# A change to a kernel

A Trainium2 kernel in raw Bass. Each change is traced through the code before it is run; then its result is given, and at the end why.

## The inputs

From the reference program:

~~~python
D_MODEL = 2048
BATCH = 1
SEQ = 256
DEPTH = 2
DEC_BATCH = 1
DEC_SEQ = 64
PAST_LEN = 512
CHUNK = 64
QBLOCK = 128
HEAD_DIM = 64
MIX_WIDTH = D_MODEL
GROUP_WIDTH = MIX_WIDTH // 4
A_HEADS = GROUP_WIDTH // HEAD_DIM
A_KV_HEADS = 2
A_WINDOW = 128
A_WIN_CHUNKS = A_WINDOW // CHUNK
B_HEADS = 4
B_QK_DIM = 64
B_V_DIM = GROUP_WIDTH // B_HEADS
C_HEADS = 8
C_Q_RANK = 384
C_KV_RANK = 128
C_NOPE = 64
C_ROPE = 32
C_V_DIM = GROUP_WIDTH // C_HEADS
ROPE_THETA = 10000.0
D_HEADS = 8
D_HEAD_DIM = GROUP_WIDTH // D_HEADS
D_FF = 4 * D_MODEL
PLE_DIM = 256
NORM_EPS = 1e-6
NEG = -1e30
IN_SPLITS = (A_HEADS * HEAD_DIM, A_KV_HEADS * HEAD_DIM, A_KV_HEADS * HEAD_DIM,
             B_HEADS * 2 * B_QK_DIM, B_HEADS * 2 * B_QK_DIM, B_HEADS * B_V_DIM,
             C_Q_RANK, C_KV_RANK, C_ROPE,
             D_HEADS * D_HEAD_DIM, D_HEADS * D_HEAD_DIM, D_HEADS * D_HEAD_DIM, D_HEADS)
IN_WIDTH = sum(IN_SPLITS)
kernel_name = 'hybrid_stream_encoder_step'
~~~

The reference program's inputs, by name, type and shape:

~~~text
x_prompt: float32 [1, 256, 2048]
x_sample: float32 [1, 64, 2048]
p_prompt: float32 [2, 1, 256, 256]
p_sample: float32 [2, 1, 64, 256]
cache_a_k: float32 [2, 1, 128, 2, 64]
cache_a_v: float32 [2, 1, 128, 2, 64]
cache_b_k: float32 [2, 1, 512, 4, 2, 64]
cache_b_v: float32 [2, 1, 512, 4, 128]
cache_c_kv: float32 [2, 1, 512, 128]
cache_c_krope: float32 [2, 1, 512, 32]
cache_d_k: float32 [2, 1, 512, 8, 64]
cache_d_v: float32 [2, 1, 512, 8, 64]
cache_d_logf: float32 [2, 1, 512, 8]
g_mix: float32 [2, 2048]
w_in: float32 [2, 2048, 4392]
a_gq: float32 [2, 64]
a_gk: float32 [2, 64]
a_sinks: float32 [2, 8]
b_gq: float32 [2, 64]
b_gk: float32 [2, 64]
b_lq1: float32 [2, 64]
b_lk1: float32 [2, 64]
b_lq2: float32 [2, 64]
b_lk2: float32 [2, 64]
b_gout: float32 [2, 128]
c_gcq: float32 [2, 384]
c_wq_up: float32 [2, 384, 768]
c_gckv: float32 [2, 128]
c_wkv_up: float32 [2, 128, 1024]
c_gqn: float32 [2, 64]
c_gkn: float32 [2, 64]
c_gqr: float32 [2, 32]
c_gkr: float32 [2, 32]
d_gq: float32 [2, 64]
d_gk: float32 [2, 64]
d_bf: float32 [2, 8]
w_out: float32 [2, 2048, 2048]
g_mlp: float32 [2, 2048]
w_up: float32 [2, 2048, 8192]
w_down: float32 [2, 8192, 2048]
g_ple: float32 [2, 2048]
w_ple: float32 [2, 256, 2048]
w_ple_gate: float32 [2, 2048, 2048]
~~~

## The kernel

This version passes the check below. Parts that the changes do not touch are left out, as marked.

~~~python
import concourse.bass as bass
from concourse import mybir
from contextlib import ExitStack
DM, SEQ, DSEQ, PAST, DEPTH = 2048, 256, 64, 512, 2
TOK = SEQ + DSEQ
CHUNK, WINDOW = 64, 128
HD = 64
ROPE, CQR, CKVR = 32, 384, 128
FF, PLE = 8192, 256
EPS = 1e-6
NEG = -1e30
KB = DM // 128
UK = 2
XW = 256 + 128
RING = 4
# ... lines 16 to 18 left out
KEYS = PAST + DSEQ
ALLK = KEYS + SEQ
T_ID, T_TRI, T_NDA, T_NDB, T_MC, T_MD, T_NDS, T_COS, T_SIN, T_END = (
    0, 128, 256, 512, 768, 896, 1024, 1600, 1648, 1696)
VECS = [("a_gq", HD), ("a_gk", HD), ("b_gq", HD), ("b_gk", HD), ("d_gq", HD), ("d_gk", HD), ("c_gcq", CQR),
# ... lines 24 to 30 left out
GROUPS = "AABBCCDD"
MAPS = 4
# ... lines 33 to 37 left out
def build(nc, I, O):
# ... lines 39 to 42 left out
    with ctx:
        f32r = mybir.dt.float32r
        top = [nc.sbuf_base + (-nc.sbuf_base) % 64]
        def sb(name, shape, dtype=f32, at=None):
            words = 1
            for n in shape[1:]:
                words *= n
            if at is None:
                at = top[0]
                top[0] += 4 * (words + (-words) % 8)
            return nc.alloc_sbuf_tensor_at(name, shape, dtype, offset=at)
        def sem(name):
            return ctx.enter_context(nc.semaphore(name))
        at = top[0]
# ... lines 57 to 59 left out
        hid = sb("hid", [128, KB, TOK])
        hhi = sb("hhi", [128, KB, TOK], f32r, early)
        early += 4 * KB * TOK // 2
        xw = sb("xw", [128, KB, XW], f32r, early)
        xv = sb("xv", [128, KB, 256], f32r, early + 4 * KB * XW)
# ... lines 65 to 67 left out
        ckvT = sb("ckvT", [128, ALLK])
        vtok5 = sb("vtok5", [128, 7, 256])
        assert top[0] <= early + 4 * KB * (XW + 256)
        top[0] = early + 4 * KB * (XW + 256)
        ysmp = sb("ysmp", [128, DM], at=early + 4 * KB * TOK // 2)
        kcache = sb("kcache", [128, 4, 256])
        wlo = sb("wlo", [128, RING, 1024], f32r, top[0] - 4 * RING * 1024)
        at = top[0]
        kT = sb("kT", [128, MAPS, ALLK])
        qT = sb("qT", [128, MAPS, TOK])
        vtok = sb("vtok", [128, 7, 256])
        prob = sb("prob", [128, 4, 960])
        probT = sb("probT", [128, 704])
# ... lines 81 to 86 stand in the diff
        at = top[0]
        whi = sb("whi", [128, RING, 1024], f32r)
        ahead = sb("ahead", [128, 3072], at=at)
        table = sb("table", [128, T_END])
        vec = sb("vec", [128, VW])
        gains = sb("gains", [128, 3, KB])
# ... lines 93 to 95 left out
        at = top[0]
        arena = sb("arena", [128, KB * TOK])
        hlo = sb("hlo", [128, KB, TOK], f32r, at)
        proj_d = arena[:, 0:3 * 1544].rearrange("p (t n) -> p t n", t=3)
        plout = arena[:, :].rearrange("p (b n) -> p b n", b=KB)
# ... lines 101 to 118 left out
        at = top[0]
# ... lines 120 to 130 left out
        ps = ctx.enter_context(nc.psum_tensor("ps", [128, 8, 512], f32))
# ... lines 132 to 142 left out
        unit_used = sem("unit_used")
        bank_full = sem("bank_full")
        half_free = sem("half_free")
# ... lines 146 to 148 left out
        gained = sem("gained")
# ... lines 150 to 155 left out
        lo_ready = sem("lo_ready")
# ... lines 157 to 190 left out
        out_copied = sem("out_copied")
        job_out = sem("job_out")
        oT_full = sem("oT_full")
# ... lines 194 to 199 stand in the diff
        ple_loaded = sem("ple_loaded")
        pleT_full = sem("pleT_full")
# ... lines 202 to 208 stand in the diff
        y_copied = sem("y_copied")
        y_copied_act = sem("y_copied_act")
        x_final = sem("x_final")
# ... lines 212 to 219 left out
        TAIL = UNITS - TAIL0
# ... lines 221 to 223 left out
        CHUNKS = 44
# ... lines 225 to 231 left out
        CHUNK_AT = {c[0]: c for cs in WIN.values() for c in cs}
# ... lines 233 to 250 left out
        STREAM = [(no, u) for no, u, t in pieces("A") if t == 0]
        N_UP = len(STREAM)
        N_WU = sum(c[1] for c in CHUNK_AT.values())
# ... lines 254 to 272 left out
        POS = {unit: i for i, unit in enumerate(STREAM)}
# ... lines 274 to 276 left out
        HL = N_WU + TAIL
# ... lines 278 to 290 left out
        STORE_AT = {g: USED[j, "PREP"] + RING for g, j in (("A", 0), ("B", 2), ("C", 4), ("D", 6))}
        SAVE_AT = N_UP
        BACK_AT = USED[3, "OT"] + RING
# ... lines 294 to 308 stand in the diff
        for j, g in enumerate(GROUPS):
            PREP[j] = [("q", m) for m in range(MAPS)]
            PREP[j] += [(k, m) for m in (range(1) if g == "A" else range(MAPS)) for k in ("kc", "kn")]
# ... lines 312 to 367 left out
        def y_target(q, t):
            if t == 2:
                return ysmp[0:DSEQ, q * 512:(q + 1) * 512]
            return hid[:, :, :].rearrange("p a b -> p (a b)")[:, t * DM + q * 512:t * DM + (q + 1) * 512]
# ... lines 372 to 382 left out
        def _(sp):
            def hold(s, value):
                sp.wait_ge(s, value)
                sp.sem_inc(sp_passed, 1)
            def load(l, q4, u, dst_cols, src, tail=False):
# ... lines 388 to 395 stand in the diff
                if len(src.shape) == 3:
                    dst = dst.rearrange("p (a n) -> p a n", a=src.shape[1])
                sp.dma_start(dst, src).then_inc(raw_loaded[s], 16)
            def chunk(l, q4, w, rows, cols, ncol, kb):
                for u in range(KB // kb):
                    src = w[l, bass.ds(rows + u * kb * 128, kb * 128), bass.ds(cols, ncol)]
                    load(l, q4, u, kb * ncol, src.rearrange("(a p) n -> p a n", p=128), True)
            def first_loads(l):
                sp.wait_ge(half_free, l * CHUNKS + 2)
# ... lines 405 to 413 stand in the diff
                g, hh = GROUPS[j], j % 2
                if j:
                    hold(prep_full, l * N_PREP + prep_no(j - 1, len(PREP[j - 1])))
                if g == "A":
                    sp.dma_start(kcache[:, 3, 0:HD], I["cache_a_k"][l, 0, :, hh, :]).then_inc(kc_loaded, 16)
                elif g in "BD":
                    src = (I["cache_b_k"][l, 0].rearrange("(t p) h c d -> p t (h c d)", p=128) if g == "B"
                           else I["cache_d_k"][l, 0].rearrange("(t p) h d -> p t (h d)", p=128))
                    sp.dma_start(kcache[:, :, :], src[:, :, hh * 256:(hh + 1) * 256]).then_inc(kc_loaded, 16)
                elif hh == 0:
                    sp.dma_start(kcache[:, :, 0:CKVR], I["cache_c_kv"][l, 0].rearrange("(t p) d -> p t d", p=128))\
                        .then_inc(kc_loaded, 16)
                    sp.dma_start(kcache[:, :, CKVR:CKVR + ROPE],
                                 I["cache_c_krope"][l, 0].rearrange("(t p) d -> p t d", p=128)).then_inc(kc_loaded, 16)
            def load_values(l, j):
# ... lines 429 to 433 left out
                if g == "A":
                    sp.dma_start(vtok[:, 3, 0:HD], I["cache_a_v"][l, 0, :, hh, :]).then_inc(vc_loaded, 16)
                elif g in "BD":
                    src = (I["cache_b_v"][l, 0].rearrange("(t p) h d -> p t (h d)", p=128) if g == "B"
                           else I["cache_d_v"][l, 0].rearrange("(t p) h d -> p t (h d)", p=128))
                    sp.dma_start(vtok[:, 0:4, :], src[:, :, hh * 256:(hh + 1) * 256]).then_inc(vc_loaded, 16)
            def store(g, dst, src):
                sp.dma_start(dst, src).then_inc(stored[g], 16)
            def store_pairs(l, g, pairs):
                sp.wait_ge(group_ready, l * 4 + "ABCD".index(g) + 1)
# ... lines 444 to 446 left out
            def store_group(l, g):
                if g == "A":
                    sp.wait_ge(group_ready, l * 4 + 1)
                    for out_p, out_s, cache, c in (("a_k_p", "a_k_s", "cache_a_k", 512), ("a_v_p", "a_v_s", "cache_a_v", 640)):
                        store(g, O[out_p][l, 0].rearrange("t h d -> t (h d)"), proj("A")[:, 1, c:c + 128])
                        store(g, O[out_s][l, 0, DSEQ:WINDOW].rearrange("t h d -> t (h d)"), proj("A")[0:DSEQ, 2, c:c + 128])
                        store(g, O[out_s][l, 0, 0:DSEQ].rearrange("t h d -> t (h d)"),
                              I[cache][l, 0, DSEQ:WINDOW].rearrange("t h d -> t (h d)"))
                elif g == "B":
# ... lines 456 to 459 left out
                elif g == "C":
                    store_pairs(l, g, [(O["c_kv_p"][l, 0], O["c_kv_s"][l, 0], CQR, CKVR),
                                       (O["c_krope_p"][l, 0], O["c_krope_s"][l, 0], 512, ROPE)])
                else:
                    store_pairs(l, g, [(O["d_k_p"][l, 0].rearrange("t h d -> t (h d)"),
                                        O["d_k_s"][l, 0].rearrange("t h d -> t (h d)"), 512, 512),
                                       (O["d_v_p"][l, 0].rearrange("t h d -> t (h d)"),
                                        O["d_v_s"][l, 0].rearrange("t h d -> t (h d)"), 1024, 512)])
# ... lines 468 to 475 stand in the diff
                    if i == BACK_AT + b:
                        if b == 0:
                            hold(job_out, l * 8 + 5)
                            hold(stored["B"], 16 * N_STORED["B"] * (l + 1))
                            sp.wait_ge(x_saved, 64 * (l + 1))
                        sp.dma_start(x[:, 4 * b:4 * b + 4, :], xsave[:, 4 * b:4 * b + 4, :]).then_inc(x_back[b], 16)
# ... lines 482 to 489 left out
            def load_gain(l):
                with nc.allow_non_contiguous_dma("feature-major gains"):
                    sp.dma_start(gains[:, 0, :], I["g_mix"][l, :].rearrange("(a p) -> p a", p=128)).then_inc(mix_loaded, 16)
            def load_embeddings(l):
                hold(job_out, l * 8 + 9)
                if l + 1 < DEPTH:
# ... lines 496 to 509 stand in the diff
                        src = (I["c_wq_up"][l, part * 128:(part + 1) * 128, hh * 384:(hh + 1) * 384] if part < 3
                               else I["c_wkv_up"][l, :, hh * 512:(hh + 1) * 512])
                        load(l, i // RING, i % RING, src.shape[1], src)
                        continue
                    if no in ("out0", "out1"):
                        (k0, k1), n = OUT_K[int(no[3])], 128 * OUT_UNIT[int(no[3])]
                        load(l, i // RING, i % RING, (k1 - k0) * n,
                             I["w_out"][l, k0 * 128:k1 * 128, u * n:(u + 1) * n].rearrange("(a p) n -> p a n", p=128))
                        continue
                    _, _, nk, ncol, c0 = CHUNK_AT[no]
                    first = {"A": W_A, "B": W_B, "C": W_C, "D": W_D}[GROUP_OF[no]]
                    cols, rows = (first + c0, ncol), (u * nk * 128, nk * 128)
                    src = I["w_in"][l, rows[0]:rows[0] + rows[1], cols[0]:cols[0] + cols[1]]
                    load(l, i // RING, i % RING, nk * cols[1], src.rearrange("(a p) n -> p a n", p=128))
                for c in range(4):
                    for u in range(2):
# ... lines 526 to 530 left out
                        load(l, (TAIL0 + n) // RING, n % RING, 1024,
                             I["w_out"][l, k * 128:(k + 2) * 128, 512 * c:512 * (c + 1)].rearrange("(a p) n -> p a n", p=128),
                             n >= RING)
                with sp.Fori(0, FG) as g:
                    with sp.Fori(0, 4) as c:
                        chunk(l, Q_MLP + 16 * g + 2 * c, I["w_up"], 0, DM * g + 512 * c, 512, 2)
                    with sp.Fori(0, 4) as c:
                        chunk(l, Q_MLP + 8 + 16 * g + 2 * c, I["w_down"], DM * g, 512 * c, 512, 2)
                for c in range(4):
                    load(l, Q_PLE, c, 1024, I["w_ple"][l, :, 512 * c:512 * (c + 1)].rearrange("(a p) n -> p a n", p=128),
                         True)
                with sp.Fori(0, 4) as c:
                    chunk(l, Q_PLE + 1 + 2 * c, I["w_ple_gate"], 0, 512 * c, 512, 2)
            for q in range(4):
                for t in range(3):
                    if q < 2:
                        sp.wait_ge(y_copied, 3 * q + t + 1)
                    elif q == 2:
                        sp.wait_ge(y_copied_act, t + 1)
                    elif t < 2:
                        sp.wait_ge(y_copied, 7 + t)
                    else:
# ... lines 553 to 560 stand in the diff
        def _(pool):
# ... lines 562 to 568 stand in the diff
            for l in range(DEPTH):
                def lower_in_place(n, cols):
                    s = n % RING
                    hold(hi_ready, l * HL + n + 1)
                    for c in range(0, cols, LO_COLS):
                        w = min(LO_COLS, cols - c)
                        last = nc.gpsimd.tensor_tensor(rlo[:, s, c:c + w], ring[:, s, c:c + w],
                                                       whi[:, s, c:c + w].bitcast(f32), ALU.subtract)
                    last.then_inc(lo_ready, 1)
                for n in range(N_WU):
                    _, _, nk, ncol, _ = CHUNK_AT[STREAM[n][0]]
                    lower_in_place(n, nk * ncol)
                hold(proj_copied, 3 * (l + 1) * N_WIN)
                nc.gpsimd.memset(cqT_pad, 0.0).then_inc(pad_cleared, 1)
                def lower_half(u4, s):
                    hold(hi_ready, l * HL + N_WU + RING * u4 + s + 1)
                    for c in range(0, 1024, LO_COLS):
                        last = nc.gpsimd.tensor_tensor(wlo[:, s, c:c + LO_COLS], ring[:, s, c:c + LO_COLS],
                                                       whi[:, s, c:c + LO_COLS].bitcast(f32), ALU.subtract)
                    last.then_inc(lo_ready, 1)
                hold(ext_ready, 4 * l + 4)
# ... lines 590 to 596 stand in the diff
        def _(pe):
            mm = nc.tensor.matmul
            def hold(s, value):
                pe.wait_ge(s, value)
                pe.sem_inc(pe_passed, 1)
# ... lines 602 to 604 left out
            def tail_unit(l, q4, u):
                hold(lo_ready, l * HL + N_WU + 4 * q4 + u + 1 - TAIL0)
                return [w[:, u % RING, :].rearrange("p (a n) -> p a n", a=UK) for w in (whi, wlo)]
            def product(out, w, k, m, x2, start, stop):
                (hi, lo), (xh, xl), cols = w, x2, slice(m * 128, (m + 1) * 128)
                mm(out, lo[:, k, cols], xh, start=start, stop=False)
                mm(out, hi[:, k, cols], xl, start=False, stop=False)
                return mm(out, hi[:, k, cols], xh, start=False, stop=stop)
            def gemm_chunk(l, q4, half, chunk_no, src, before_unit=None, before_last=None, units=KB // UK, first=0):
                nk = UK
                hold(half_free, l * CHUNKS + chunk_no + 1)
                for u in range(units):
                    w = tail_unit(l, q4, first + u)
# ... lines 618 to 627 left out
                    last.then_inc(unit_used, 1)
# ... lines 629 to 641 left out
            def transpose_y(q):
                for t in range(3):
                    if q == 0 and t == 0:
                        hold(half_free, DEPTH * CHUNKS + 1)
                    if 3 * q + t > 3:
                        hold(y_copied, 3 * q + t - 3)
                    n = 128 if t < 2 else DSEQ
                    for k in range(4):
                        last = tr(ps[0:n, y_bank(q, t), k * 128:(k + 1) * 128], x[:, q * 4 + k, t * 128:t * 128 + n])
                    last.then_inc(y_full, 1)
            def transpose_last_y():
                hold(y_copied, 6)
                for k in range(4):
                    hold(x_final, k + 1)
                    for t in range(3):
                        n = 128 if t < 2 else DSEQ
                        last = tr(ps[0:n, y_bank(3, t), k * 128:(k + 1) * 128], x[:, 12 + k, t * 128:t * 128 + n])
# ... lines 659 to 662 left out
                mm(ps[:, 4 * half + 3, 0:TOK], ones_r[:, :], acc_halves[:, 1, :], start=True, stop=False)
                mm(ps[:, 4 * half + 3, 0:TOK], ones_r[:, :], acc_halves[:, 0, :], start=False, stop=True).then_inc(rms_summed, 1)
            def w_in_piece(l, no, u, t):
# ... lines 666 to 672 stand in the diff
                    if no == 0:
                        hold(xsplit, l * KB + min(KB, (u + 1) * nk))
                hi, lo = (w[:, n % RING, 0:nk * ncol].rearrange("p (a n) -> p a n", a=nk) for w in (whi, rlo))
                out = chunk_out(l, no, t, ncol)
                for k in range(nk):
                    kk = u * nk + k
                    head = xw[:, kk, t * 128:(t + 1) * 128]
# ... lines 680 to 682 left out
                    last = mm(out, head, hi[:, k, :], start=False, stop=(kk == KB - 1))
                if t == 2:
                    last.then_inc(unit_used, 1)
                elif u == units - 1:
                    last.then_inc(proj_full, 1)
            def w_out_block(l, r, b, part):
                if part == 0 and b < 3 and r == 0:
                    hold(proj_copied, 3 * ((l + 1) * N_WIN - 1) + b + 1)
                elif part == 0:
                    hold(wout_added, l * 2 * KB + r * KB + b - 2)
# ... lines 693 to 696 left out
                at = POS[f"out{r}", b // per_unit]
# ... lines 698 to 703 left out
                if part == OUT_PARTS[r] - 1:
                    last.then_inc(unit_used if b % per_unit == per_unit - 1 else wout_full, 1)
# ... lines 706 to 710 left out
            def tr(out, in_):
                return nc.tensor.transpose(out, in_, ident[0:in_.shape[0], 0:in_.shape[0]])
            def prep(l, j):
                g = GROUPS[j] if j != "lat" else None
                for i, (what, m) in enumerate(PREP[j]):
# ... lines 716 to 719 left out
                    if what in ("q", "cq", "kn", "ckvn"):
# ... lines 721 to 728 left out
                        tr(ps[0:w, b, s:s + DSEQ], src(2)[0:DSEQ, :]).then_inc(prep_full, 1)
# ... lines 730 to 734 left out
            def latents(l, hh):
# ... lines 736 to 743 left out
                for t in range(3):
# ... lines 745 to 749 left out
                    else:
                        last.then_inc(unit_used, 3)
# ... lines 752 to 771 left out
                last.then_inc(unit_used, 1)
# ... lines 773 to 801 left out
            def transpose_probs(l, it):
# ... lines 803 to 820 left out
                tr(sample[0:DSEQ, nb * 64:(nb + 1) * 64], P[0:DSEQ, nb * 128:nb * 128 + 64]).then_inc(probsT_ready, 1)
# ... lines 822 to 836 left out
            def attention(l, j):
# ... lines 838 to 869 left out
                hold(job_out, l * 8 + j + 2)
                for fb in range(2):
                    b = 4 - fb
# ... lines 873 to 894 stand in the diff
                            last = mm(rms_out(l)[:, tile:tile + 1], acc[:, tile * 128:(tile + 1) * 128], ones[:, 0:1],
                                      start=True, stop=True)
# ... lines 897 to 941 left out
                for c in range(4):
                    hold(half_free, l * CHUNKS + 36 + c + 1)
                    w = tail_unit(l, Q_PLE, c)
                    for m in range(4):
# ... lines 946 to 948 left out
                        last.then_inc(bank_full if m < 3 else unit_used, 1)
# ... lines 950 to 971 left out
        def sq_views(name):
            out, at = [], 0
# ... lines 974 to 977 left out
        def prep_target(j, what, m, b):
# ... lines 979 to 982 left out
            if what == "ckvn":
                return ckvT[:, PAST:ALLK], ps[:, b, 0:TOK]
# ... lines 985 to 987 left out
            if what == "kn":
                return kT[0:K, m, PAST:ALLK], ps[0:K, b, 0:TOK]
# ... lines 990 to 994 left out
        def _(act):
            A = nc.scalar.activation
            def halves(l, units):
                for n in units:
                    s = n % RING
                    _, _, nk, ncol, _ = CHUNK_AT[STREAM[n][0]]
                    act.wait_ge(raw_loaded[s], 16 * (l * SLOT + n // RING + 1))
                    act.wait_ge(unit_used, l * UNITS + n + 1)
                    A(whi[:, s, 0:nk * ncol], ring[:, s, 0:nk * ncol], ACT.Copy).then_inc(hi_ready, 1)
# ... lines 1004 to 1016 stand in the diff
                    act.wait_ge(unit_used, l * UNITS + RING * n + s + 1)
                    A(whi[:, s, :], ring[:, s, :], ACT.Copy).then_inc(hi_ready, 1)
            def x_uppers(p, b0):
                for b in range(b0, b0 + 4):
                    A(xhi[:, b, :], x[:, b, :], ACT.Copy, scale=gains[:, p, b:b + 1]).then_inc(x_upper, 1)
# ... lines 1022 to 1025 left out
            def rms_root(l, n, src, dst):
                act.wait_ge(rms_summed, l * N_RMS + n + 1)
                A(dst, src, ACT.Sqrt, bias=eps[:, 0:1], scale=1.0 / DM).then_inc(rms_ready, 1)
            def norm_squares(name):
                for (src, t, h, w, _), dst in zip(norm_views(name), sq_views(name)):
                    last = A(dst, src, ACT.Square)
# ... lines 1032 to 1045 left out
            def latent_copies(l, hh):
                for i in range(0, 7, 2):
                    if i < 6:
                        act.wait_ge(lat_full, l * 16 + 8 * hh + 2 + i + 1)
                    else:
                        act.wait_ge(unit_used, l * UNITS + POS["lat", 4 * hh + 3] + 1 + RING)
# ... lines 1052 to 1057 left out
            def ahead_of(l, j, i):
                if (j, i) == (4, 0):
                    norm_root(l, "L5")
                if (j, i) == (4, 1):
                    act.wait_ge(fz_ready, 2 * l + 1)
                    A(fsm[:, 2, :], fsm[:, 1, :], ACT.Exp, scale=-1.0).then_inc(fz_act, 1)
# ... lines 1064 to 1069 left out
            def prep(l, j):
                for i in range(0, len(PREP[j]), 2):
                    what, m = PREP[j][i]
                    act.wait_ge(prep_full, l * N_PREP + prep_no(j, i) + 1)
                    dst, src = prep_target(j, what, m, i % 4)
                    A(dst, src, ACT.Copy).then_inc(prep_copied[0], 1)
# ... lines 1076 to 1090 left out
            def attention(l, j):
# ... lines 1092 to 1095 left out
                for i, it in enumerate(its):
# ... lines 1097 to 1108 left out
                    A(probT[:, 384:384 + nb * 64], sample[:, 0:nb * 64], ACT.Copy)
                    A(probT[0:DSEQ, 384 + nb * 64:448 + nb * 64], sample[0:DSEQ, nb * 64:nb * 64 + 64], ACT.Copy)\
# ... lines 1111 to 1113 left out
                    halves(l, HALVES.get((j, f"V{i}"), ()))
# ... lines 1115 to 1120 left out
                halves(l, HALVES.get((j, "out"), ()))
                if j == len(GROUPS) - 1:
                    upper_halves(l, TAIL0 // RING, (0, 1))
                for fb in range(2):
                    act.wait_ge(oT_full, l * 16 + 2 * j + fb + 1)
                    dst = hhi if GROUPS[j] == "D" else hid
                    A(dst[:, 2 * j + fb, :], ps[:, 4 - fb, 0:TOK], ACT.Copy).then_inc(hid_copied, 1)
            act.wait_ge(cleared, 1)
# ... lines 1129 to 1135 stand in the diff
                    gain_blocks(l, 12, KB)
                for q in range(4):
                    halves(l, (4 + q,))
                    A(plout[:, 4 * q:4 * q + 4, :], x[:, 4 * q:4 * q + 4, :], ACT.Square).then_inc(first_squared, 1)
                halves(l, range(8, 11))
                rms_root(l, 0, rms_out(l), rroot[:, 0:3])
                halves(l, range(11, N_UP + LEAD))
                act.wait_ge(proj_copied, 3 * (l * N_WIN + DONE_A))
                norm(l, "A", HALVES[0, "prep"][0:1])
                for j, g in enumerate(GROUPS):
                    if j == 2:
# ... lines 1147 to 1150 left out
                        halves(l, HALVES[2, "prep"][1:])
# ... lines 1152 to 1157 left out
                    if j == 0:
                        halves(l, HALVES[j, "prep"][1:])
                    if j in (1, 3):
                        halves(l, HALVES[j, "prep"])
# ... lines 1162 to 1167 stand in the diff
                    x_uppers(1, 4 * c)
                    if c < 3:
                        A(hid[:, 4 * c:4 * c + 4, :], x[:, 4 * c:4 * c + 4, :], ACT.Square).then_inc(mlp_squares, 1)
                A(hid[:, 12:16, :], x[:, 12:16, :], ACT.Square).then_inc(mlp_squares, 1)
# ... lines 1172 to 1176 left out
                act.wait_ge(half_free, l * CHUNKS + 2 + 4 + 8 * FG)
                for s in range(RING):
                    x_uppers(2, 4 * s)
                    upper_halves(l, Q_PLE + 1, (s,))
                    A(hid[:, 4 * s:4 * s + 4, :], x[:, 4 * s:4 * s + 4, :], ACT.Square).then_inc(gate_squares, 1)
                for i in range(2, 9):
                    if i == 8 and l + 1 < DEPTH:
                        upper_halves(l, Q_PLE + i, (0, 1))
                        act.wait_ge(mix_loaded, 16 * (l + 2))
                        act.wait_ge(half_free, (l + 1) * CHUNKS + 1)
                        gain_blocks(l + 1, 0, 4)
# ... lines 1188 to 1200 left out
            for q, t in ((2, 0), (2, 1), (2, 2), (3, 2)):
                act.wait_ge(y_full, 3 * q + t + 1)
                n = 128 if t < 2 else DSEQ
                A(y_target(q, t), ps[0:n, y_bank(q, t), :], ACT.Copy).then_inc(y_copied_act, 1)
        @block.vector
        def _(dve):
# ... lines 1207 to 1218 left out
            def first_split(l, b0, b1):
                dve.wait_ge(mix_loaded, 16 * (l + 1))
                for b in range(b0, b1):
                    dve.wait_ge(gained, l * KB + b + 1)
                    g, head = gains[:, 0, b:b + 1], xw[:, b, :].bitcast(f32)
                    V.scalar_tensor_tensor(out=xv[:, b, :], in0=x[:, b, 0:256], scalar=g, in1=head[:, 0:256],
                                           op0=ALU.mult, op1=ALU.subtract)
                    V.scalar_tensor_tensor(out=xw[:, b, TOK:XW], in0=x[:, b, 256:TOK], scalar=g, in1=head[:, 256:TOK],
                                           op0=ALU.mult, op1=ALU.subtract).then_inc(xsplit, 1)
# ... lines 1228 to 1238 left out
            def split_blocks(l, p, b0, b1):
                for b in range(b0, b1):
                    dve.wait_ge(x_upper, l * 2 * KB + KB * (p - 1) + b + 1)
                    V.scalar_tensor_tensor(out=xlo[:, b, :], in0=x[:, b, :], scalar=gains[:, p, b:b + 1],
                                           in1=xhi[:, b, :].bitcast(f32), op0=ALU.mult, op1=ALU.subtract).then_inc(split_ready, 1)
            def copy_chunk(l, no):
                _, units, nk, ncol, c0 = CHUNK_AT[no]
# ... lines 1246 to 1250 left out
                for t in range(3):
                    if t < 2:
                        dve.wait_ge(proj_full, l * 2 * N_WIN + 2 * no + t + 1)
                    else:
                        dve.wait_ge(unit_used, l * UNITS + POS[no, units - 1] + 1 + RING)
# ... lines 1256 to 1258 left out
                    dst, src = proj(g)[:, t, c0:c0 + ncol], chunk_out(l, no, t, ncol)
# ... lines 1260 to 1265 left out
            def filled(l, j, place, which=slice(None)):
# ... lines 1267 to 1269 left out
                for r, b, part in OUT_AT.get((j, place), [])[which]:
# ... lines 1271 to 1274 left out
                    if b % OUT_UNIT[r] < OUT_UNIT[r] - 1:
                        dve.wait_ge(wout_full, l * KB // 2 + b // 2 + 1)
                    else:
                        dve.wait_ge(unit_used, l * UNITS + POS[f"out{r}", b // OUT_UNIT[r]] + 1 + RING)
                    add(x[:, b, :], ps[:, out_bank(l, r * KB + b), 0:TOK], x[:, b, :]).then_inc(wout_added, 1)
# ... lines 1280 to 1306 left out
            def latent_copies(l, hh):
                for t in range(3):
                    if t < 2:
                        dve.wait_ge(lat_full, l * 16 + 8 * hh + t + 1)
                    else:
                        dve.wait_ge(unit_used, l * UNITS + POS["lat", 4 * hh + 2] + 1 + RING)
# ... lines 1313 to 1405 left out
            def prep(l, j):
                for i in range(1, len(PREP[j]), 2):
                    what, m = PREP[j][i]
                    dve.wait_ge(prep_full, l * N_PREP + prep_no(j, i) + 1)
                    dst, src = prep_target(j, what, m, i % 4)
                    V.tensor_copy(dst, src).then_inc(prep_copied[1], 1)
# ... lines 1412 to 1494 left out
            def block_done(l, n0, no, m, units=8):
                if m < 3:
                    dve.wait_ge(bank_full, l * 3 * CHUNKS + 3 * no + m + 1)
                else:
                    dve.wait_ge(unit_used, l * UNITS + n0 + units + RING)
            def add_chunk(l, n0, no, half, blk, units=8):
# ... lines 1501 to 1505 left out
                last.then_inc(half_free, 1)
            V.memset(ps[:, :, :], 0.0).then_inc(x_copied, 1)
# ... lines 1508 to 1528 stand in the diff
                done(mul(otmp[:, 0, HD:2 * HD], v("b_lq2"), v("b_lk2")))
                V.tensor_reduce(lam[:, 0:2], otmp[:, 0, 0:2 * HD].rearrange("p (a d) -> p a d", a=2), X, ALU.add)\
                    .then_inc(lam_in, 1)
# ... lines 1532 to 1534 left out
                for j, g in enumerate(GROUPS):
# ... lines 1536 to 1542 left out
                    if j == 4:
# ... lines 1544 to 1555 left out
                        filled(l, j, "lat", slice(0, 4))
# ... lines 1557 to 1559 left out
                        filled(l, j, "lat", slice(4, None))
# ... lines 1561 to 1566 left out
                    prep(l, j)
                    filled(l, j, "prep")
                    attention(l, j)
# ... lines 1570 to 1575 stand in the diff
                        done(V.tensor_copy(pleh[:, :, :], ps[:, 4:6, 0:TOK]))
                        V.tensor_tensor(plel[:, :, :], ps[:, 4:6, 0:TOK], pleh[:, :, :].bitcast(f32), ALU.subtract)\
                            .then_inc(pleT_copied, 1)
                    add_chunk(l, TAIL0 + 2 * c, c, c % 2, 4 * c, units=2)
                    dve.wait_ge(half_free, l * CHUNKS + 2 + c + 1)
                    split_blocks(l, 1, 4 * c, 4 * c + 4)
                dve.wait_ge(mlp_squares, (l + 1) * 4)
                done(add_blocks(hid[:, :, :]))
# ... lines 1584 to 1589 left out
                for g in range(FG):
                    for c in range(4):
                        for m in range(4):
# ... lines 1593 to 1597 left out
                            else:
                                ins.then_inc(half_free, 1)
                                dve.wait_ge(half_free, l * CHUNKS + 2 + 4 + 8 * g + c + 1)
# ... lines 1601 to 1606 left out
                gain_blocks = 0
                for c in range(4):
# ... lines 1609 to 1611 left out
                    last.then_inc(half_free, 1)
                    if c == 0:
                        dve.wait_ge(half_free, l * CHUNKS + 2 + 4 + 8 * FG)
# ... lines 1615 to 1626 left out
                def finish(b):
# ... lines 1628 to 1632 left out
                    elif b % 4 == 3:
                        last.then_inc(half_free, 1)
                for b in range(KB):
# ... lines 1636 to 1638 left out
                    if b == 12 and l == DEPTH - 1:
                        for i in range(6):
# ... lines 1641 to 1643 left out
                            V.tensor_copy(y_target(q, t), ps[0:n, y_bank(q, t), :]).then_inc(y_copied, 1)
# ... lines 1645 to 1652 left out
                if l + 1 < DEPTH:
                    dve.wait_ge(half_free, (l + 1) * CHUNKS + 2)
            for t in range(2):
                dve.wait_ge(y_full, 10 + t)
                V.tensor_copy(y_target(3, t), ps[:, y_bank(3, t), :]).then_inc(y_copied, 1)
# ... lines 1658 to 1689 left out
def kernel(**inputs):
# ... lines 1691 to 1694 left out
    arrays, I, O = {}, {}, {}
    for name, a in {**inputs, **constants()}.items():
        a = np.ascontiguousarray(a)
        arrays[f"in_{name}"] = a
        I[name] = nc.dram_tensor(f"in_{name}", a.shape, mybir.dt.from_np(a.dtype), kind="ExternalInput").ap()
    for name, shape in OUTS:
        O[name] = nc.dram_tensor(f"out_{name}", shape, mybir.dt.float32, kind="ExternalOutput").ap()
# ... lines 1702 to 1704 left out
~~~

## The check

Each version is built for the chip and then run in the instruction-level simulator with its race detector on. The run must end, and the outputs must be finite and agree with the reference within bounds. A version can fail by a data race, a semaphore race, a deadlock, NaN or inf, wrong values, a read of memory that it has not written, or a refusal by the build. The simulator fills memory that was never written with NaN and refuses most reads of bytes that still belong to an earlier tile.

## Change 1, to the kernel above

~~~diff
--- before.py
+++ after.py
@@ -81,6 +81,8 @@
         xhi = sb("xhi", [128, KB, TOK], f32r, at)
         xlo = sb("xlo", [128, KB, TOK], f32r, at + 4 * KB * TOK + 64)
         assert at + 8 * KB * TOK + 64 <= top[0]
+        xtok = sb("xtok", [128, 2, DM], at=at)
+        xtok_s = sb("xtok_s", [128, DM], at=at + 4 * (MAPS * ALLK + MAPS * TOK + 7 * 256))
         at = top[0]
         ring = sb("ring", [128, RING, 1024])
         rlo = sb("rlo", [128, RING, 1024], f32r, at)
@@ -194,6 +196,7 @@
         hid_copied = sem("hid_copied")
         mix_loaded = sem("mix_loaded")
         vec_loaded = sem("vec_loaded")
+        gains_loaded = sem("gains_loaded")
         kc_loaded = sem("kc_loaded")
         vc_loaded = sem("vc_loaded")
         fc_loaded = sem("fc_loaded")
@@ -202,7 +205,9 @@
         pleT_copied = sem("pleT_copied")
         stored = {g: sem(f"stored_{g}") for g in "ABCD"}
         table_loaded = sem("table_loaded")
-        x_loaded = sem("x_loaded")
+        x_in = [sem(f"x_in{q}") for q in range(4)]
+        y_stored = sem("y_stored")
+        masks_loaded = sem("masks_loaded")
         x_full = sem("x_full")
         x_copied = sem("x_copied")
         y_full = sem("y_full")
@@ -294,15 +299,13 @@
         assert max(KEYS_AT.values()) < TAIL0 + RING and max(VALUES_AT.values()) < TAIL0 + RING
         JOB_END = [1 + max(i for i, it in enumerate(ITEMS) if it[0] == j) for j in range(len(GROUPS))]
         def out_bank(l, b):
-            return 5 + (b + (1 if l else 0)) % 3
+            return 5 + (b + 1) % 3
         def chunk_out(l, no, t, ncol):
-            if l == 0:
-                return ps[:, (0 if no == 1 else 5) + t, 0:ncol]
             if no < 2:
                 return ps[:, 3 * no + t, 0:ncol]
             return ps[:, (6, 7, 5)[t], 0:ncol]
         def rms_out(l):
-            return ps[:, 6 if l else 3, 0:3]
+            return ps[:, 6, 0:3]
         NORM = {n: i for i, n in enumerate(["A", "B", "O2", "O3", "C", "L4", "L5", "D"])}
         N_NORM = len(NORM)
         PREP = {}
@@ -388,8 +391,9 @@
                 s = u % RING
                 if tail:
                     sp.wait_ge(lo_ready, l * HL + N_WU + 4 * q4 + u + 1 - TAIL0 - RING)
-                elif l and q4 == 0:
-                    sp.wait_ge(lo_ready, l * HL + u + 1 - RING)
+                elif q4 == 0:
+                    if l:
+                        sp.wait_ge(lo_ready, l * HL + u + 1 - RING)
                 else:
                     sp.wait_ge(unit_used, l * UNITS + 4 * q4 + u + 1)
                 dst = ring[:, s, 0:dst_cols]
@@ -405,9 +409,10 @@
                 for name, w in VECS:
                     src = I[name][l, :] if name != "lam_init" else I["lam_init"][l, :]
                     sp.dma_start(vec[:, VOFF[name]:VOFF[name] + w], src.partition_broadcast(128)).then_inc(vec_loaded, 16)
+            def later_loads(l):
                 with nc.allow_non_contiguous_dma("feature-major gains"):
                     for i, name in enumerate(("g_mlp", "g_ple")):
-                        sp.dma_start(gains[:, 1 + i, :], I[name][l, :].rearrange("(a p) -> p a", p=128)).then_inc(vec_loaded, 16)
+                        sp.dma_start(gains[:, 1 + i, :], I[name][l, :].rearrange("(a p) -> p a", p=128)).then_inc(gains_loaded, 16)
                 sp.dma_start(flog[:, 0:4, :], I["cache_d_logf"][l, 0, :, :].rearrange("(t p) h -> p t h", p=128))\
                     .then_inc(fc_loaded, 16)
             def load_keys(l, j):
@@ -468,8 +473,12 @@
                     store(g, O["d_logf_p"][l, 0].rearrange("(t p) h -> p t h", p=128), flog[:, 5:7, :])
                     store(g, O["d_logf_s"][l, 0], flog[0:DSEQ, 4, :])
             def beside(l, i):
-                if i == RING:
+                if l and i == RING:
+                    sp.wait_ge(half_free, l * CHUNKS + 2)
+                if i == 8:
                     first_loads(l)
+                if i == 16:
+                    later_loads(l)
                 for b in range(4):
                     if i == SAVE_AT + b:
                         sp.dma_start(xsave[:, 4 * b:4 * b + 4, :], x[:, 4 * b:4 * b + 4, :]).then_inc(x_saved, 16)
@@ -496,14 +505,20 @@
                     load_gain(l + 1)
                 sp.dma_start(otmp[:, 0:2, :], I["p_prompt"][l, 0].rearrange("(t p) n -> p t n", p=128)).then_inc(ple_loaded, 16)
                 sp.dma_start(otmp[0:DSEQ, 2, :], I["p_sample"][l, 0]).then_inc(ple_loaded, 16)
-            for tile in range(2):
-                sp.dma_start(hid[:, :, :].rearrange("p a b -> p (a b)")[:, tile * DM:(tile + 1) * DM],
-                             I["x_prompt"][0, tile * 128:(tile + 1) * 128, :]).then_inc(x_loaded, 16)
-            sp.dma_start(arena[0:DSEQ, 0:DM], I["x_sample"][0, :, :]).then_inc(x_loaded, 16)
+            def load_x(q):
+                cols = slice(512 * q, 512 * (q + 1))
+                for tile in range(2):
+                    sp.dma_start(xtok[:, tile, cols], I["x_prompt"][0, tile * 128:(tile + 1) * 128, cols]).then_inc(x_in[q], 16)
+                sp.dma_start(xtok_s[0:DSEQ, cols], I["x_sample"][0, :, cols]).then_inc(x_in[q], 16)
             for l in range(DEPTH):
                 if l == 0:
+                    load_x(0)
                     load_gain(l)
                 for i, (no, u) in enumerate(STREAM):
+                    if l == 0 and 1 <= i < 4:
+                        load_x(i)
+                    if l == 0 and i == 8:
+                        sp.dma_start(table[:, T_TRI:], I["table"][:, T_TRI:]).then_inc(masks_loaded, 16)
                     beside(l, i)
                     if no == "lat":
                         hh, part = u // 4, u % 4
@@ -553,8 +568,8 @@
                         sp.wait_ge(y_copied_act, 4)
                     cols = slice(q * 512, (q + 1) * 512)
                     dst = O["y_sample"][0, :, cols] if t == 2 else O["y_prompt"][0, t * 128:(t + 1) * 128, cols]
-                    sp.dma_start(dst, y_target(q, t)).then_inc(x_loaded, 16)
-            sp.wait_ge(x_loaded, 48 + 12 * 16)
+                    sp.dma_start(dst, y_target(q, t)).then_inc(y_stored, 16)
+            sp.wait_ge(y_stored, 12 * 16)
             for g in "ABCD":
                 sp.wait_ge(stored[g], 16 * N_STORED[g] * DEPTH)
         @block.gpsimd
@@ -562,7 +577,7 @@
             def hold(s, value):
                 pool.wait_ge(s, value)
                 pool.sem_inc(pool_passed, 1)
-            pool.dma_start(table[:, :], I["table"]).then_inc(table_loaded, 16)
+            pool.dma_start(table[:, 0:T_TRI], I["table"][:, 0:T_TRI]).then_inc(table_loaded, 16)
             for t, val in ((ones[:, :], 1.0), (eps[:, :], EPS), (proj_ac[:, :, :], 0.0), (mx[:, :, :], 0.0), (flog[:, :, :], 0.0)):
                 nc.gpsimd.memset(t, val)
             nc.gpsimd.memset(sums[:, :, :], 1.0).then_inc(cleared, 1)
@@ -590,7 +605,7 @@
                 with pool.Fori(0, TAIL // RING) as u4:
                     for s in range(RING):
                         lower_half(u4, s)
-        N_VEC = len(VECS) + 2
+        N_VEC = len(VECS)
         KC = [1, 2, 3, 4, 6, 6, 7, 8]
         VC = [1, 2, 3, 4, 4, 4, 5, 6]
         @block.tensor
@@ -666,7 +681,7 @@
                 _, units, nk, ncol, _ = CHUNK_AT[no]
                 n = POS[no, u]
                 if u == 0 and no > 1:
-                    before = (1 if l and t == 2 else 0) if no == 2 else no - 1
+                    before = (1 if t == 2 else 0) if no == 2 else no - 1
                     hold(proj_copied, 3 * (l * N_WIN + before) + t + 1)
                 if t == 0:
                     hold(lo_ready, l * HL + n + 1)
@@ -873,22 +888,28 @@
                     for t, o, n in ((0, 256, DSEQ), (1, 0, 128), (2, 128, 128)):
                         last = tr(ps[:, b, o:o + n], otok[0:n, t, fb * 128:(fb + 1) * 128])
                     last.then_inc(oT_full, 1)
+            def transpose_x(q):
+                hold(x_in[q], 48)
+                for k in range(4 * q, 4 * q + 4):
+                    if k >= 5:
+                        hold(x_copied, k - 5 + 2)
+                    cols = slice(k * 128, (k + 1) * 128)
+                    tr(ps[:, 3 + k % 5, 0:128], xtok[:, 0, cols])
+                    tr(ps[:, 3 + k % 5, 128:256], xtok[:, 1, cols])
+                    tr(ps[:, 3 + k % 5, 256:TOK], xtok_s[0:DSEQ, cols]).then_inc(x_full, 1)
+            pe.sem_inc(unit_used, RING)
             hold(table_loaded, 16)
             hold(cleared, 1)
-            hold(x_loaded, 48)
             hold(x_copied, 1)
-            hflat = hid[:, :, :].rearrange("p a b -> p (a b)")
-            for k in range(KB):
-                if k >= 8:
-                    hold(x_copied, k - 8 + 2)
-                tr(ps[:, k % 8, 0:128], hflat[:, k * 128:(k + 1) * 128])
-                tr(ps[:, k % 8, 128:256], hflat[:, DM + k * 128:DM + (k + 1) * 128])
-                tr(ps[:, k % 8, 256:TOK], arena[0:DSEQ, k * 128:(k + 1) * 128]).then_inc(x_full, 1)
-            pe.sem_inc(unit_used, RING)
+            transpose_x(0)
+            transpose_x(1)
             for l in range(DEPTH):
-                hold(half_free, l * CHUNKS + (1 if l else 2))
+                if l:
+                    hold(half_free, l * CHUNKS + 1)
                 for no, u, t in pieces("A"):
                     w_in_piece(l, no, u, t)
+                    if l == 0 and (no, t) == (0, 2) and u in (1, 3):
+                        transpose_x(2 + u // 2)
                     if (no, u, t) == (1, 0, 2):
                         hold(acc_ready, l * 3 + 1)
                         for tile in range(3):
@@ -1004,13 +1025,12 @@
             def gain_blocks(l, b0, b1):
                 for b in range(b0, b1):
                     A(xw[:, b, 0:TOK], x[:, b, :], ACT.Copy, scale=gains[:, 0, b:b + 1]).then_inc(gained, 1)
-            def gain_pass(l):
-                halves(l, (0,))
-                act.wait_ge(half_free, l * CHUNKS + 2)
-                for b in range(KB):
-                    A(xw[:, b, 0:TOK], x[:, b, :], ACT.Copy, scale=gains[:, 0, b:b + 1]).then_inc(gained, 1)
-                    if b in (2, 5, 8):
-                        halves(l, (b // 3 + 1,))
+            def gain_pass():
+                for q in range(4):
+                    for b in range(4 * q, 4 * q + 4):
+                        act.wait_ge(x_copied, b + 2)
+                        gain_blocks(0, b, b + 1)
+                    halves(0, ((0,), (1,), (2, 3), ())[q])
             def upper_halves(l, n, slots=range(RING)):
                 for s in slots:
                     act.wait_ge(raw_loaded[s], 16 * (l * SLOT + n + 1))
@@ -1129,7 +1149,7 @@
             for l in range(DEPTH):
                 if l == 0:
                     act.wait_ge(mix_loaded, 16)
-                    gain_pass(l)
+                    gain_pass()
                 else:
                     halves(l, (3,))
                     act.wait_ge(half_free, l * CHUNKS + 2)
@@ -1162,6 +1182,7 @@
                     prep(l, j)
                     attention(l, j)
                 upper_halves(l, TAIL0 // RING, (2, 3))
+                act.wait_ge(gains_loaded, 32 * (l + 1))
                 for c in range(4):
                     upper_halves(l, TAIL0 // RING + 1 + c // 2, (2 * (c % 2), 2 * (c % 2) + 1))
                     act.wait_ge(half_free, l * CHUNKS + 2 + c + 1)
@@ -1508,21 +1529,24 @@
             dve.sem_inc(job_out, 1)
             dve.wait_ge(cleared, 1)
             V.tensor_copy(ones_r[:, :], ones[:, :])
-            for k in range(KB):
-                dve.wait_ge(x_full, k + 1)
-                last = V.tensor_copy(x[:, k, :], ps[:, k % 8, 0:TOK])
-                if k < KB - 1:
-                    last.then_inc(x_copied, 1)
-            last.then_inc(half_free, 2)
-            dve.wait_ge(half_free, 2)
+            for q in range(4):
+                for k in range(4 * q, 4 * q + 4):
+                    dve.wait_ge(x_full, k + 1)
+                    V.tensor_copy(x[:, k, :], ps[:, 3 + k % 5, 0:TOK]).then_inc(x_copied, 1)
+                first_split(0, 4 * q, 4 * q + 4)
+            dve.wait_ge(x_copied, KB + 1)
+            dve.sem_inc(half_free, 2)
             for l in range(DEPTH):
                 here[0] = l * STEPS
                 count[0] = 0
-                first_split(l, 4 if l else 0, KB)
+                if l:
+                    first_split(l, 4, KB)
                 first_squares(l)
                 copy_chunk(l, 0)
                 copy_chunk(l, 1)
                 dve.wait_ge(vec_loaded, 16 * N_VEC * (l + 1))
+                if l == 0:
+                    dve.wait_ge(masks_loaded, 16)
                 V.tensor_scalar(v("a_sinks"), v("a_sinks"), HD ** 0.5, None, ALU.mult)
                 V.tensor_scalar(v("b_gout"), v("b_gout"), vec[:, VOFF["lam_init"] + 1:VOFF["lam_init"] + 2], None, ALU.mult)
                 mul(otmp[:, 0, 0:HD], v("b_lq1"), v("b_lk1"))
@@ -1570,6 +1594,7 @@
                 assert count[0] < STEPS - 40
                 split_heads(l, 7)
                 dve.wait_ge(stored["D"], 16 * N_STORED["D"] * (l + 1))
+                dve.wait_ge(gains_loaded, 32 * (l + 1))
                 for c in range(4):
                     if c == 2:
                         dve.wait_ge(pleT_full, l + 1)
~~~

### Trace

1. The diff in order.
 - `xtok` (2×2048 words) at the `kT` base and `xtok_s` (2048 words) at the `prob` base.
 - Semaphores `gains_loaded`, `x_in[0..3]`, `y_stored`, `masks_loaded` come in; `x_loaded` goes.
 - `out_bank`, `chunk_out`, `rms_out` lose their layer-0 forms.
 - `load` drops its `unit_used` wait for the first four units of layer 0.
 - `first_loads` moves from i=4 to i=8; `later_loads` (gains 1, 2, `flog`) runs at i=16.
 - x loads in four column quarters; the table splits into identity (pool) and the rest (SP).
 - The output wait becomes `y_stored` 192; `N_VEC` becomes `len(VECS)`.
 - `before` loses `l and`; PE gets `transpose_x` on banks 3 to 7.
 - ACT `gain_pass` follows `x_copied`; ACT and DVE wait `gains_loaded`; DVE interleaves copies with `first_split`.

2. Aliases. `kT` has 4×832=3328 words, `qT` 1280, `vtok` 1792, so `prob` starts at word 6400. `xtok` covers words 0 to 4095: all of `kT` and 768 words of `qT`. It stops before `vtok` at 4608, so an early `load_values` does not touch it. `xtok_s` covers 2048 of the 3840 words of `prob`. The first later writers of `kT` and `qT` are `prep` copies behind `prep_full`, which PE raises after its x transposes. `prob` is first overwritten by the squares of `norm(l, "A")`, behind ACT's `proj_copied` wait, and is filled by attention later still. The pool's startup memsets name `ones`, `eps`, `proj_ac`, `mx`, `flog`, `sums`, none of these buffers by name; their addresses are left out.

3. Who writes the transposes' inputs? `load_x(q)` issues three DMAs of 16 on `x_in[q]`, and PE has `hold(x_in[q], 48)`, the full total. `tr` reads rows 0:64 of `xtok_s`, all loaded. The identity is columns 0:128, loaded by the pool and held through `table_loaded` 16. No unwritten byte is read.

4. Bank reuse. Block k goes to `3 + k % 5`. Memset raises `x_copied` to 1, and block b's copy to b+2. k=5 reuses bank 3 and holds 2, which is block 0 copied. k=8 reuses bank 6 and holds 5, block 3 copied. k=15 reuses bank 3 and holds 12, block 10 copied. The count has one writer in order, so no other increment can stand in. Meanwhile chunk 0 accumulates in banks 0, 1, 2, which are distinct, so these transposes do not disturb its bits either (the Trainium skill's PSUM page limits a clear to one bank).

5. Could the interleaving deadlock? A unit u of chunk 0 holds `xsplit` at (u+1)·nk. The chunk tables are left out. A slot holds 1024 words and `halves(l, (4 + q,))` followed by `range(8, 11)` around the rms fits eight units of two blocks. With nk=2: units 0 and 1 need xsplit 2 and 4, from quarter 0. ACT gains blocks 0–3, halves unit 0, gains 4–7, halves unit 1. PE finishes unit 1 and issues `transpose_x(2)`. ACT gains 8–11, then halves 2 and 3. Units 2 and 3 need 6 and 8, from quarter 1. PE finishes unit 3 and issues `transpose_x(3)`; ACT gains 12–15. Unit 4 needs 10 and unit 7 needs 16. The order advances. With nk=4 unit 2 would need 12 and unit 3 would need 16 before `transpose_x(3)`, which would stop; the printed indices point away from that.

6. DVE side of the same chain. Quarter 0 copies four blocks, then `first_split(0, 0, 4)` waits `gained` 1 to 4. ACT's gain of block b waits `x_copied` b+2, already raised. `transpose_x(1)` at k=7 needs only `x_copied` 4. Nothing waits backward. The split reads x just copied by the same engine: is that read-after-write ordered? The `gained` wait passes through ACT's `x_copied` wait, so it is ordered by completion.

7. SP at startup. Loads 0–3 wait on nothing; ring has no earlier user. i=4 waits `unit_used` 5: PE's opening `sem_inc(unit_used, RING)` plus unit 0. i=7 waits 8, unit 3. At i=8 `first_loads` waits `half_free` 2, raised after the last split and before any need for unit 8. All x DMAs were issued by i=3, so no cycle forms.

8. Removed `half_free` waits. PE and ACT lose theirs in layer 0; ACT now waits per block, PE through `xsplit`. `dve.sem_inc(half_free, 2)` is a sequencer increment, which the PSUM page warns does not mean completion. `dve.wait_ge(x_copied, KB + 1)` precedes it, so all 17 completions are in. That also orders SP's `xsave` read at `SAVE_AT`, since SP passed `half_free` 2 at i=8. DVE's earlier `cleared` wait orders the pool's memset of `flog` ahead of the DMA at i=16.

9. Chunk 1 in banks 3, 4, 5 has no `proj_copied` hold. Might PE overwrite block 15 in bank 3, or 10–12 elsewhere? Chunk 0's last unit held `xsplit` 16; each split waits `gained`, hence the copy. Block 15's read is over, and so is block 13's from bank 6 before `rms_out` writes there.

10. The unified banks. Chunk 2, t=0 uses bank 6 and holds `proj_copied` 1; t=2 uses bank 5 and holds 6, chunk 1's t=2 copy. The rms row in bank 6 must be read first; the copy's wait on the root is in left-out lines, with layer 1 already using this arrangement and identical counts. `out_bank` gives 6, 7, 5 for b=0, 1, 2; the holds `...+ b + 1` name the last chunk's t=b in (6, 7, 5). They match.

11. Masks. Columns from 128 are loaded at i=8; DVE waits `masks_loaded` 16 after `copy_chunk(1)`, before rope or masks. Other engines' table uses are unprinted; work in `prep` and attention follows DVE's results.

12. Gains and vectors. `first_loads` issues `len(VECS)` DMAs on `vec_loaded`, equal to `N_VEC`. `later_loads` adds 32 per layer; ACT waits 32·(l+1) before `x_uppers(1, ...)` and DVE before `split_blocks(l, 1, ...)`. In layer 1 SP passed `half_free` CHUNKS+2 at i=4, so layer 0's readers are finished. For layer 1 that wait still precedes i=8 and i=16.

13. Outputs. Twelve stores each add 16 to `y_stored`, and the wait is 192. The old offset of 48 for input loads went with `x_loaded`. A net six semaphores are added against a hardware 256; the full total is not printed.

14. Weighing. No certain fault appears. The riskiest access is chunk 1's first write to bank 3 after block 15's transpose, closed by `hold(xsplit, l * KB + min(KB, (u + 1) * nk))`. The remaining doubts are chunk 0's unit count and early table readers in left-out lines. The forecast is a pass.

Verdict before the run: it passes the check (chance of passing: 80 in 100).

### Result

The version passed the check. It also gave the right result on a Trainium2 chip.

## Why change 1 passed

A near version failed with a data race:

~~~text
RaceCondition: Single-core race (core 0)
READ(wlo_62) without proper synchronization with prior op WRITE(kcache_61) that updates kc_loaded to 144, but this READ only waited on kc_loaded >= 128. The prior op is SDMA packets on HWDGE queue of SP (qSPDynamicHW) engines 0,1,2,3,4,5,6,7,8,9,10,11,12,13,14,15 (#494 on engine 0).
Prior Instruction I-764 :  SP DMACopy out=[dt.float32@kcache_61_set+768:[[1024, 128], [1, 64]]] in=[dt.float32@in_cache_a_k_set+16384:[[128, 128], [1, 64]]] queue=qSPDynamicHW mode=Copy oob_is_err=True cce_op=AluOpType.bypass single_packet=False ant_dge_precooked=True  update:S[kc_loaded]+=16
[cut]
~~~

From that version to this one:

~~~diff
--- before.py
+++ after.py
@@ -474,4 +474,6 @@
                     store(g, O["d_logf_s"][l, 0], flog[0:DSEQ, 4, :])
             def beside(l, i):
+                if l and i == RING:
+                    sp.wait_ge(half_free, l * CHUNKS + 2)
                 if i == 8:
                     first_loads(l)
~~~

The weakest place is layer 1's first key load. `wlo` is placed at `top[0] - 4 * RING * 1024`, directly after `kcache` is allocated, so the last 1024 of its 4096 words, slot 3, are `kcache`. For j = 0 `load_keys` has no `hold`, since that stands under `if j:`. Layer 0's gate products can still be reading `wlo` when SP, ahead of the other engines, starts layer 1.

Before the change `first_loads` ran at `i == RING` and its `half_free` wait held SP back. The change moves it to i = 8. The passing version keeps the wait at i = 4 with `if l and i == RING:` and `sp.wait_ge(half_free, l * CHUNKS + 2)`, which is 46 in layer 1.

The near version lacks exactly those two lines. Its message names I-764, a write of `kcache` from `in_cache_a_k` at +16384, which is layer 1, raising `kc_loaded` to 144. The `wlo` read had waited only for 128, layer 0's eight loads. The cut message names no reading instruction; it is likely a layer 0 gate product of PE. That the load runs at i = 4 is inferred, because `KEYS_AT` is not printed: from i = 5 on, SP has also passed the `unit_used` wait of the load at i = 4, which in layer 1 needs PE to have finished that layer's unit 0.

The deciding rule is in the code and the message: bytes under two names need a wait between one engine's last read of the old name and a write of the new name that another engine makes or issues.

The trace in hindsight. The pass was forecast, but the trace never examined the access the near version broke. Step 2 checked the aliases of `xtok` and `xtok_s`, not `wlo` over `kcache`. Step 12 quoted the right wait, `half_free` CHUNKS+2 at i=4, yet used it only for gains and vectors. Step 14 named chunk 1's bank 3 as riskiest.

Step 9 is false in "10–12 elsewhere": 3 + 10 % 5 is 3, so block 10 is also in bank 3; blocks 11 and 12 are in banks 4 and 5. Its closing line still holds.

Step 5 inferred nk = 2 from printed indices, and steps 10 and 11 leaned on left-out lines; the passing run shows no deadlock, missing mask or rms conflict there.

To carry over. When a load block that begins with a wait is moved later on a DMA queue, list every later DMA on that queue that the wait also held back, and check which of them write bytes that another name still reads, here `kcache` under `wlo`.
